# A change to a kernel

A Trainium2 kernel in raw Bass. Each change is traced through the code before it is run; then its result is given, and at the end why.

## The inputs

From the reference program:

~~~python
D_MODEL = 1024
BATCH = 1
SEQ = 512
DEPTH = 1
RMS_EPS = 1e-5
HG_EXPAND = 128
HG_HEADS = D_MODEL // HG_EXPAND
HG_DK = HG_EXPAND
HG_DV = D_MODEL // HG_HEADS
HG_FDIM = HG_HEADS * HG_DK
HG_VW = HG_HEADS * HG_DV
HG_CHUNK = 64
SWA_HEADS = 16
SWA_KV_HEADS = 4
SWA_GROUP = SWA_HEADS // SWA_KV_HEADS
SWA_HEAD_DIM = 64
SWA_QW = SWA_HEADS * SWA_HEAD_DIM
SWA_KW = SWA_KV_HEADS * SWA_HEAD_DIM
SWA_WINDOW = 128
SWA_BLOCK = 128
T5_BUCKETS = 32
T5_MAX_EXACT = 16
T5_MAX_DIST = 128
MEM_LEN = 256
XA_HEADS = 4
XA_HEAD_DIM = D_MODEL // XA_HEADS
N_EXPERTS = 32
TOP_K = 4
D_FF = D_MODEL
SWIGLU_ALPHA = 1.702
SWIGLU_LIMIT = 7.0
MOE_BLOCK = 128
IN_WIDTHS = (HG_FDIM, HG_FDIM, HG_VW, HG_VW, SWA_QW, SWA_KW, SWA_KW, D_MODEL, D_MODEL)
IN_COLS = sum(IN_WIDTHS)
kernel_name = 'hybrid_hgrn2_swa_sink_moe_block'
_drawn_inputs = setup_inputs
def setup_inputs(seed: int = 0) -> dict:
    key = jax.random.key(seed)
    ks = jax.random.split(key, 26)
    L, D, E = DEPTH, D_MODEL, N_EXPERTS
    def nrm(k, shape, scale):
        return scale * jax.random.normal(k, shape, jnp.float32)
    return {
        'x': nrm(ks[0], (BATCH, SEQ, D), 1.0),
        'mem': nrm(ks[1], (BATCH, MEM_LEN, D), 1.0),
        't5_table': nrm(ks[2], (T5_BUCKETS, SWA_HEADS), 0.5),
        'lb_logits': nrm(ks[3], (DEPTH + 1, HG_FDIM), 0.5),
        'norm_mix': 1.0 + nrm(ks[4], (L, D), 0.1),
        'w_in': nrm(ks[5], (L, D, IN_COLS), D ** -0.5),
        'b_gates': nrm(ks[6], (L, 2, D), 0.1),
        'hg_norm_gain': 1.0 + nrm(ks[7], (L, HG_DV), 0.1),
        'swa_sinks': nrm(ks[8], (L, SWA_HEADS), 0.5),
        'w_branch_a': nrm(ks[9], (L, HG_VW, D), HG_VW ** -0.5),
        'w_branch_b': nrm(ks[10], (L, SWA_QW, D), SWA_QW ** -0.5),
        'w_mix_out': nrm(ks[11], (L, D, D), D ** -0.5),
        'norm_xa': 1.0 + nrm(ks[12], (L, D), 0.1),
        'xa_w_q': nrm(ks[13], (L, D, XA_HEADS * XA_HEAD_DIM), D ** -0.5),
        'xa_w_k': nrm(ks[14], (L, D, XA_HEADS * XA_HEAD_DIM), D ** -0.5),
        'xa_w_v': nrm(ks[15], (L, D, XA_HEADS * XA_HEAD_DIM), D ** -0.5),
        'xa_w_o': nrm(ks[16], (L, XA_HEADS * XA_HEAD_DIM, D), (XA_HEADS * XA_HEAD_DIM) ** -0.5),
        'norm_ffn': 1.0 + nrm(ks[17], (L, D), 0.1),
        'w_router': nrm(ks[18], (L, D, E), D ** -0.5),
        'b_router': nrm(ks[19], (L, E), 0.01),
        'w_gate_up': nrm(ks[20], (L, E, D, 2 * D_FF), D ** -0.5),
        'b_gate_up': nrm(ks[21], (L, E, 2 * D_FF), 0.02),
        'w_down': nrm(ks[22], (L, E, D_FF, D), D_FF ** -0.5),
        'b_down': nrm(ks[23], (L, E, D), 0.02),
        'norm_final': 1.0 + nrm(ks[24], (D,), 0.1),
    }
def setup_inputs(seed=0):
    import zlib
    import numpy as np
    out = dict(_drawn_inputs(seed))
    spreads = {}
    factors = {'swa_sinks': 4.0, 'b_gate_up': 5.343, 'b_down': 6.09}
    for name, (base, spread) in spreads.items():
        noise = np.random.default_rng([zlib.crc32(name.encode()), seed]).standard_normal(out[name].shape)
        drawn = base * np.exp(spread * noise) if base else spread * noise
        out[name] = jnp.asarray(drawn.astype(out[name].dtype))
    for name, factor in factors.items():
        out[name] = (out[name] * factor).astype(out[name].dtype)
    return out
~~~

## The kernel

This version passes the check below. Parts that the changes do not touch are left out, as marked.

~~~python
import math
from contextlib import ExitStack
import numpy as np
import concourse.bass as bass
from concourse import mybir
P = 128
D = 1024
T = 512
NT = T // P
KD = D // P
MEM = 256
NM = MEM // P
HG_HEADS = 8
HG_PAIRS = HG_HEADS // 2
LEVELS = (64, 32, 16, 8, 4, 2, 1)
SWA_HEADS, SWA_KV, SWA_GROUP, SWA_HD = 16, 4, 4, 64
WINDOW = 128
T5_BUCKETS, T5_EXACT, T5_MAX = 32, 16, 128
XA_HEADS, XA_HD = 4, 256
E = 32
TOPK = 4
FF = 1024
EPS = 1e-5
ALPHA, LIMIT = 1.702, 7.0
NEG = -1e30
COL_Q, COL_F, COL_I, COL_G = 0, 1024, 2048, 3072
COL_SQ, COL_SK, COL_SV, COL_GA, COL_GB = 4096, 5120, 5376, 5632, 6656
MAXB = T * TOPK // P + E
SKIP = 4096
LINE = 384
SLOT = 2048
RING = 3
WPB = 12
F32, F32R, BF16 = mybir.dt.float32, mybir.dt.float32r, mybir.dt.bfloat16
I32, I8 = mybir.dt.int32, mybir.dt.int8
ALU = mybir.AluOpType
ACT = mybir.ActivationFunctionType
AX = mybir.AxisListType.X
N_V, N_HG, N_GA, N_SK, N_SV, N_SQ, N_GB, N_MX, N_XK, N_XV, N_XQ, N_WO = 0, 4, 16, 24, 25, 26, 30, 38, 42, 46, 50, 54
N_DENSE = 58
def proj_jobs():
    def pairs(n, name, first):
        return [((name, first + i), 2 * (n % 2) + i) for i in range(2)]
# ... lines 44 to 80 left out
def t5_bucket_of(dist):
    if dist < T5_EXACT:
        return dist
    f = np.float32
    large = T5_EXACT + int(np.log(f(dist) / f(T5_EXACT)) / f(math.log(T5_MAX / T5_EXACT)) * f(T5_BUCKETS - T5_EXACT))
    return min(large, T5_BUCKETS - 1)
def build(nc, x, mem, t5_table, lb_logits, norm_mix, w_in, b_gates, hg_norm_gain, swa_sinks, w_branch_a,
# ... lines 88 to 92 left out
    KB = 1024
    RAW, HI, LO = base, base + 24 * KB, base + 48 * KB
    H0 = base + 72 * KB
    O0 = H0 + 32 * KB
    V0 = O0 + 32 * KB
    U0 = V0 + 16 * KB
    S0 = U0 + 32 * KB
    C0 = S0 + 16 * KB
    def at(name, shape, dt, off):
        return nc.alloc_sbuf_tensor_at(name, [P] + list(shape), dt, offset=off)
    raw = [at(f"raw{i}", [SLOT], F32, RAW + i * 8 * KB) for i in range(RING)]
    whi = [at(f"whi{i}", [SLOT], F32R, HI + i * 8 * KB) for i in range(RING)]
    wlo = [at(f"wlo{i}", [SLOT], F32R, LO + i * 8 * KB) for i in range(RING)]
# ... lines 106 to 118 left out
    A = at("A", [T], F32, S0 + 4 * KB)
    ON = at("ON", [T], F32, S0 + 6 * KB)
    EG = at("EG", [T], F32, S0 + 8 * KB)
    KDt = at("KDt", [3 * P], F32, S0 + 10 * KB)
    KDT = at("KDT", [3 * P], F32, S0 + 10 * KB + 1536)
    ST = at("ST", [3 * P], F32, S0 + 13 * KB)
# ... lines 125 to 137 left out
    xg = at("xg", [D], F32, H0)
    xgT_hi, xgT_lo = at("xgT_hi", [KD, P], F32R, H0 + 4 * KB), at("xgT_lo", [KD, P], F32R, H0 + 8 * KB)
    act = at("act", [FF], F32, H0 + 12 * KB)
    glu = at("glu", [FF], F32, H0 + 16 * KB)
    sig = at("sig", [FF], F32, H0 + 20 * KB)
    aT_hi, aT_lo = at("aT_hi", [KD, P], F32R, H0 + 24 * KB), at("aT_lo", [KD, P], F32R, H0 + 28 * KB)
    ysb = at("ysb", [D], F32, O0)
    biasf = at("biasf", [3 * D], F32, U0)
    biasS = at("biasS", [3 * D], BF16, U0 + 12 * KB)
    r0 = U0 + 18 * KB
    gbc = at("gbc", [D], F32, r0)
    small = [r0 + 4 * KB]
    def sm(name, shape, dt=F32, where=small):
        n = int(np.prod(shape)) * {F32: 4, F32R: 4, I32: 4, BF16: 2, I8: 1}[dt]
        off = where[0]
        where[0] = off + (n + 31) // 32 * 32
        return at(name, shape, dt, off)
# ... lines 155 to 168 left out
    selt = sm("selt", [P], BF16); idx = sm("idx", [1], I32); idy = sm("idy", [1], I32); U_lt = sm("U_lt", [P], BF16)
# ... lines 170 to 176 left out
    def co(name, shape, dt=F32):
        return sm(name, shape, dt, cc)
    ident = co("ident", [P]); scan1 = co("scan1", [T])
# ... lines 180 to 184 left out
    gmark = co("gmark", [2]); mx = co("mx", [4]); mn = co("mn", [4]); es = co("es", [4]); dn = co("dn", [4]); rd = co("rd", [4])
    line = at("line", [LINE], F32, S0); t5T = at("t5T", [T5_BUCKETS], F32, S0 + 2 * KB)
    GATE = [at(f"gate{i}", [T], F32, S0 + (8 + 2 * i) * KB) for i in range(2)]
    assert cc[0] <= nc.sbuf_usable_end, cc[0] - nc.sbuf_usable_end
    ps = [ctx.enter_context(nc.psum_tensor(f"bank{i}", [P, 512], F32)) for i in range(8)]
    line_d = nc.dram_tensor("line_d", [SWA_HEADS, LINE], F32, kind="Internal").ap()
    lines_d = nc.dram_tensor("lines_d", [P, SWA_HEADS * LINE], F32, kind="Internal").ap()
    mark_d = nc.dram_tensor("mark_d", [1, 2], F32, kind="Internal").ap()
    h3_d = nc.dram_tensor("h3_d", [T, D], F32, kind="Internal").ap()
    y_d = nc.dram_tensor("y_d", [T * TOPK, D], F32, kind="Internal").ap()
    def sem(name):
        return ctx.enter_context(nc.semaphore(name))
# ... lines 197 to 205 left out
    res_in, rt_in, h3_out, bf_in = sem("res_in"), sem("rt_in"), sem("h3_out"), sem("bf_in")
# ... lines 207 to 221 left out
    xg_clear, idy_ready = sem("xg_clear"), sem("idy_ready")
# ... lines 223 to 226 left out
    h3g_ready, wr_hi_s, wr_ready, ex_in, ex_out = sem("h3g_ready"), sem("wr_hi_s"), sem("wr_ready"), sem("ex_in"), sem("ex_out")
    ch_ready, onehot, list_ready, biasS_ready, disp_const = (sem("ch_ready"), sem("onehot"), sem("list_ready"),
                                                             sem("biasS_ready"), sem("disp_const"))
    m_raw = [sem(f"m_raw{i}") for i in range(RING)]
    m_hid = [sem(f"m_hid{i}") for i in range(RING)]
    m_lod = [sem(f"m_lod{i}") for i in range(RING)]
    m_used = sem("m_used")
    idx_ready, xg_in, xgT_full, xgT_hi_r, xgT_ready = sem("idx_ready"), sem("xg_in"), sem("xgT_full"), sem("xgT_hi_r"), sem("xgT_ready")
    sel_ready, gmin, gsig, act_ready, aT_full, aT_hi_r, aT_ready = (sem("sel_ready"), sem("gmin"), sem("gsig"), sem("act_ready"),
                                                                    sem("aT_full"), sem("aT_hi_r"), sem("aT_ready"))
    glu_free, y_copied, y_out = sem("glu_free"), sem("y_copied"), sem("y_out")
# ... lines 238 to 242 left out
    for key, b in proj_jobs() + side_jobs():
        ordinal[key], bank_of[key] = seen[b], b
        seen[b] += 1
    def full(eng, key):
        eng.wait_ge(bank_full[bank_of[key]], full_at[key])
    full_at, fcount = {}, [0] * 8
    for key, b in proj_jobs() + side_jobs():
# ... lines 250 to 252 left out
    def opened(eng, key):
        if ordinal[key]:
            eng.wait_ge(bank_free[bank_of[key]], ordinal[key])
    def free(ins, key):
        ins.then_inc(bank_free[bank_of[key]], 1)
    def was_freed(eng, key):
        eng.wait_ge(bank_free[bank_of[key]], ordinal[key] + 1)
    def used(eng, n):
        eng.wait_ge(w_used, n + 1)
    class Chain:
        def __init__(self):
            self.n = {}
        def inc(self, ins, s):
            ins.then_inc(s, 1)
            self.n[id(s)] = self.n.get(id(s), 0) + 1
        def last(self, eng, s):
            eng.wait_ge(s, self.n[id(s)])
    W = w_in[0]
    def cols_slot(w, c0, n=256):
        return w.rearrange("(k p) c -> p k c", p=P)[:, :, c0:c0 + n]
    def half_slot(w, c, kh):
        return w.rearrange("(k p) c -> p k c", p=P)[:, 4 * kh:4 * kh + 4, 512 * c:512 * c + 512]
# ... lines 275 to 312 left out
        raw_at.append(so_far[n % RING])
    def h2(tile_, k, t):
        return tile_[:, k, t * P:(t + 1) * P]
    POOL_LO = (4, 9)
    def place(j):
        return (N_DENSE + j) % RING
    block = ctx.enter_context(nc.Block())
    @block.sync
    def _(sp):
# ... lines 322 to 324 left out
        for n in range(N_DENSE):
            if n >= RING:
                sp.wait_ge(lo_done[n % RING], n // RING)
            for dst, src in slot_loads(n, raw[n % RING][:]):
                sp.dma_start(dst, src).then_inc(raw_in[n % RING], 16)
            if n == RING:
                sp.wait_ge(line_in, 1)
# ... lines 332 to 335 left out
            if n == N_SK + 4:
# ... lines 337 to 339 left out
                for p_ in range(2):
                    src = bass.AP(lines_d.tensor, (8 * p_) * LINE + P - 1,
                                  [[SWA_HEADS * LINE - 1, P], [LINE, 8], [1, 256]])
                    sp.dma_start(bias[p_][:], src).then_inc(bias_in, 16)
            if n == N_GB + 2:
                sp.wait_ge(s_max, 16)
# ... lines 346 to 350 left out
        for t in range(NT):
            sp.wait_ge(h3g_ready, t + 1)
            sp.dma_start(hd[t], h3g[:, t, :]).then_inc(h3_out, 16)
        sp.wait_ge(list_ready, 1)
        nb = sp.value_load(nb_i[0:1, 0:1], min_val=1, max_val=MAXB - 1)
        for p_ in range(RING):
            sp.wait_ge(lo_done[p_], (N_DENSE - 1 - p_) // RING + 1)
        with sp.Fori(0, nb) as k:
            e = sp.value_load(bex_i[0:1, bass.ds(k, 1)], min_val=0, max_val=E - 1)
            gu = w_gate_up[0][bass.ds(e, 1)].rearrange("a (k p) c -> p (a k) c", p=P)
            dn_ = w_down[0][bass.ds(e, 1)].rearrange("a (k p) c -> p (a k) c", p=P)
            for j in range(WPB):
                sp.wait_ge(m_lod[place(j)], k * (WPB // RING) + j // RING + 1)
                if j < 8:
                    c, kh = divmod(j, 2)
                    col = (c % 2) * FF + (c // 2) * 512
                    src = gu[:, 4 * kh:4 * kh + 4, col:col + 512]
                else:
                    kh, oc = divmod(j - 8, 2)
                    src = dn_[:, 4 * kh:4 * kh + 4, oc * 512:oc * 512 + 512]
                sp.dma_start(raw[place(j)][:].rearrange("p (k c) -> p k c", c=512), src).then_inc(m_raw[place(j)], 16)
        sp.wait_ge(blocks_done, 1)
        yv = y_d.rearrange("(t p r) d -> t r p d", p=P, r=TOPK)
        for i in range(NT * TOPK):
            if i >= 8:
                sp.wait_ge(yg_used, i - 7)
            sp.dma_start(yg[i % 8][:], yv[i // TOPK, i % TOPK]).then_inc(yg_in[i % 8], 16)
        ot = out[0].rearrange("(t p) d -> t p d", p=P)
        for t in range(NT):
            sp.wait_ge(fin_ready, t + 1)
            sp.dma_start(ot[t], fin[:, t, :]).then_inc(out_done, 16)
        sp.wait_ge(out_done, 16 * NT)
        sp.wait_ge(h3_out, 16 * NT)
        sp.wait_ge(line_out, 16)
        sp.wait_ge(lines_out, 16)
    @block.gpsimd
    def _(pool):
        g = nc.gpsimd
        ck = Chain()
        def step(ins):
            ck.inc(ins, pool_step)
            ck.last(pool, pool_step)
# ... lines 393 to 408 left out
        def rstd_of(src, i, n, s, scale):
            step(g.tensor_scalar(rs[:, i:i + n], src, scale, EPS, ALU.mult, ALU.add))
            g.tensor_tensor(rs[:, i:i + n], rs[:, i:i + n], mhalf[:, i:i + n], ALU.pow).then_inc(s, 1)
        def norm(stage):
            for t in range(NT):
                pool.wait_ge(sumsq, NT * stage + t + 1)
                if stage:
                    pool.wait_ge(xn_ready, NT * (stage - 1) + t + 1)
                rstd_of(ss[:, t:t + 1], t, 1, rstd, 1.0 / D)
        norm(0)
        def hgrn(hp):
            for h in (2 * hp, 2 * hp + 1):
                b = h % 4
                G = hG[b]
                pool.wait_ge(G_ready, h + 1)
                for i, c in enumerate(LEVELS):
                    n = 7 * h + i
                    L = lev[n % 2]
# ... lines 427 to 451 left out
        def cast(a, b):
            step(g.tensor_copy(biasS[a:b, :], biasf[a:b, :]))
        def rest(a, b):
            step(g.tensor_tensor(biasf[a:b, :], biasf[a:b, :], biasS[a:b, :], ALU.subtract))
# ... lines 456 to 471 left out
        norm(2)
        pool.wait_ge(list_ready, 1)
        pool.wait_ge(h3_out, 16 * NT)
        nb = pool.value_load(nb_i[0:1, 0:1], min_val=1, max_val=MAXB - 1)
        def gather():
            g.indirect_dma_start(xg[:], None, h3_d, bass.IndirectOffsetOnAxis(ap=idx[:, 0:1], axis=0),
                                 bounds_check=T - 1, oob_is_err=False).then_inc(xg_in, 16)
        pool.dma_start(mark_d, gmark[0:1, :]).then_inc(y_out, 16)
        pool.wait_ge(idx_ready, 1)
        pool.wait_ge(xg_clear, 1)
        gather()
        with pool.Fori(0, nb) as k:
            pool.wait_ge(idx_ready, k + 2)
            pool.wait_ge(xgT_full, k * 2 + 2)
            g.tensor_tensor(gmark[:, 0:1], gmark[:, 0:1], gmark[:, 0:1], ALU.add)
            gather()
            for j in POOL_LO:
                p_ = place(j)
                pool.wait_ge(m_hid[p_], k * (WPB // RING) + j // RING + 1)
                g.tensor_tensor(wlo[p_][:], raw[p_][:], whi[p_][:].bitcast(F32), ALU.subtract).then_inc(m_lod[p_], 1)
            pool.wait_ge(idy_ready, k + 1)
            pool.wait_ge(y_copied, k * 2 + 4)
            g.tensor_tensor(gmark[:, 1:2], gmark[:, 1:2], gmark[:, 1:2], ALU.add)
            g.indirect_dma_start(y_d, bass.IndirectOffsetOnAxis(ap=idy[:, 0:1], axis=0), ysb[:], None,
                                 bounds_check=T * TOPK - 1, oob_is_err=False).then_inc(y_out, 16)
        for t in range(NT):
            pool.wait_ge(fin_sq, t + 1)
            rstd_of(ss[:, t:t + 1], t, 1, fin_rs, 1.0 / D)
    @block.scalar
    def _(act_):
        s = nc.scalar
        ck = Chain()
        def vec(dst, src, sm_=const_in):
            act_.dma_start(dst, src).then_inc(sm_, 16)
        vec(gain[0][:], norm_mix[0].rearrange("(k p) -> p k", p=P))
        vec(gain[1][:], norm_xa[0].rearrange("(k p) -> p k", p=P))
# ... lines 508 to 514 left out
        CONSTS = 16 * 10
        nxt = [0]
        def split_to(n):
            while nxt[0] <= min(n, N_DENSE - 1):
                m = nxt[0]
                nxt[0] += 1
                act_.wait_ge(raw_in[m % RING], raw_at[m])
                if m >= RING:
                    used(act_, m - RING)
                s.activation(whi[m % RING][:], raw[m % RING][:], ACT.Copy).then_inc(hi_done[m % RING], 1)
        def norm(stage, src, wait_src):
            for t in range(NT):
                wait_src(t)
                s.activation(xn[:, t, :], src[:, t, :], ACT.Square, accum_out=ss[:, t:t + 1]).then_inc(sumsq, 1)
        def to_hT(stage):
            for k in range(KD):
                full(act_, ("T", stage, k))
                s.activation(hT_hi[:, k, :], ps[bank_of[("T", stage, k)]][:], ACT.Copy,
                             scale=gain[stage][:, k:k + 1]).then_inc(hT_hi_ready, 1)
# ... lines 534 to 575 left out
        def x_part(h):
            was_freed(act_, ("X", h))
            s.activation(o_hi[:, h, :], ON[:], ACT.Copy).then_inc(o_hi_ready, 1)
            yield
        def advance(gen, n):
            for _ in range(n):
                next(gen, None)
# ... lines 583 to 684 left out
        def q_evac(h):
            split_to(N_XQ + h + 2)
            used(act_, N_XQ + h)
            for i in range(2):
                free(s.activation(qx[h % 2][:, i, :], ps[bank_of[("xq", 2 * h + i)]][:], ACT.Copy), ("xq", 2 * h + i))
# ... lines 690 to 711 left out
        for q in range(3):
            act_.dma_start(biasf[32 * q:32 * q + 32, 0:2 * FF], b_gate_up[0]).then_inc(bf_in, 16)
            act_.dma_start(biasf[32 * q:32 * q + 32, 2 * FF:3 * FF], b_down[0]).then_inc(bf_in, 16)
        act_.dma_start(gbc[:], bass.AP(norm_ffn.tensor, 0, [[0, P], [1, D]])).then_inc(rt_in, 16)
        act_.dma_start(wr[:], w_router[0].rearrange("(k p) e -> p k e", p=P)).then_inc(rt_in, 16)
        act_.dma_start(br[:], bass.AP(b_router.tensor, 0, [[0, P], [1, E]])).then_inc(rt_in, 16)
        norm(2, res, lambda t: was_freed(act_, ("wo", 1, t)))
        act_.wait_ge(rt_in, 48)
        s.activation(wr_hi[:], wr[:], ACT.Copy).then_inc(wr_hi_s, 1)
        to_hT(2)
        act_.wait_ge(ex_in, 1)
        s.activation(ex[:], ex[:], ACT.Exp).then_inc(ex_out, 1)
        act_.wait_ge(list_ready, 1)
        nb = act_.value_load(nb_i[0:1, 0:1], min_val=1, max_val=MAXB - 1)
        used(act_, N_DENSE - 1)
        def xg_hi(cnt):
            for q in range(2):
                act_.wait_ge(xgT_full, cnt + q + 1)
                s.activation(xgT_hi[:, 4 * q:4 * q + 4, :], ps[6 + q][:].rearrange("p (k t) -> p k t", k=4),
                             ACT.Copy).then_inc(xgT_hi_r, 1)
        xg_hi(0)
        act_.sem_inc(y_copied, 2)
        with act_.Fori(0, nb) as k:
            def hi(j):
                p_ = place(j)
                act_.wait_ge(m_raw[p_], k * (16 * WPB // RING) + 16 * (j // RING + 1))
                act_.wait_ge(m_used, k * WPB + j + 1)
                s.activation(whi[p_][:], raw[p_][:], ACT.Copy).then_inc(m_hid[p_], 1)
            for j in range(4):
                hi(j)
            for half in range(2):
                if half == 0:
                    hi(4), hi(5)
                else:
                    hi(8), hi(9)
                act_.wait_ge(gmin, k * 2 + half + 1)
                s.activation(sig[:, 512 * half:512 * half + 512], glu[:, 512 * half:512 * half + 512],
                             ACT.Sigmoid, scale=ALPHA).then_inc(gsig, 1)
                if half == 0:
                    hi(6)
                else:
                    hi(10)
                act_.wait_ge(aT_full, k * 2 + half + 1)
                s.activation(aT_hi[:, 4 * half:4 * half + 4, :], ps[6 + half][:].rearrange("p (k t) -> p k t", k=4),
                             ACT.Copy).then_inc(aT_hi_r, 1)
                if half == 0:
                    hi(7)
                else:
                    hi(11)
            xg_hi(k * 2 + 2)
            for oc in range(2):
                if oc == 0:
                    act_.wait_ge(y_out, k * 16 + 16)
                act_.wait_ge(m_used, k * WPB + 10 + oc + 1 + 3)
                s.activation(ysb[:, 512 * oc:512 * oc + 512], ps[4 + oc][:], ACT.Copy).then_inc(y_copied, 1)
        act_.wait_ge(y_out, nb * 16 + 16)
        act_.wait_ge(xg_in, nb * 16 + 16)
        act_.wait_ge(xgT_ready, nb * 2 + 2)
        act_.sem_inc(blocks_done, 1)
        act_.wait_ge(h3_out, 16 * NT)
        act_.dma_start(gfin[:], bass.AP(norm_final.tensor, 0, [[0, P], [1, D]])).then_inc(fin_in, 16)
        for t in range(NT):
            act_.wait_ge(yg_used, TOPK * (t + 1))
            s.activation(fin[:, t, :], res[:, t, :], ACT.Square, accum_out=ss[:, t:t + 1]).then_inc(fin_sq, 1)
    @block.vector
    def _(dve):
        v = nc.vector
        ck = Chain()
        def step(ins):
            ck.inc(ins, dve_step)
            ck.last(dve, dve_step)
        nxt = [0]
        def split_to(n):
            while nxt[0] <= min(n, N_DENSE - 1):
                m = nxt[0]
                nxt[0] += 1
                dve.wait_ge(hi_done[m % RING], m // RING + 1)
                v.tensor_tensor(wlo[m % RING][:], raw[m % RING][:], whi[m % RING][:].bitcast(F32),
                                ALU.subtract).then_inc(lo_done[m % RING], 1)
        def norm(stage, src):
            for t in range(NT):
                dve.wait_ge(rstd, NT * stage + t + 1)
                v.tensor_scalar(xn[:, t, :], src[:, t, :], rs[:, t:t + 1], None, ALU.mult).then_inc(xn_ready, 1)
        def to_hT(stage):
            for k in range(KD):
                key = ("T", stage, k)
                dve.wait_ge(hT_hi_ready, KD * stage + k + 1)
                ins = v.scalar_tensor_tensor(out=hT_lo[:, k, :], in0=ps[bank_of[key]][:], scalar=gain[stage][:, k:k + 1],
                                             in1=hT_hi[:, k, :].bitcast(F32), op0=ALU.mult, op1=ALU.subtract)
                free(ins, key)
# ... lines 802 to 822 left out
        def hgrn(hp):
            for h in (2 * hp, 2 * hp + 1):
# ... lines 825 to 832 left out
                for i, c in enumerate(LEVELS):
                    n = 7 * h + i
                    L = lev[n % 2]
# ... lines 836 to 873 left out
        def take(h, i):
            c = LEVELS[i]
            key = ("L", h, i + 1)
            full(dve, key)
            was_freed(dve, ("L", h, i))
            src = ps[bank_of[key]][:].rearrange("p (b c) -> p b c", c=2 * c)[:, :, c:2 * c]
            dst = A[:].rearrange("p (b c) -> p b c", c=2 * c)[:, :, c:2 * c]
            ins = v.copy_predicated(dst, lmask[:, i, :].rearrange("p (b c) -> p b c", c=c), src)
            free(ins, key)
        def x_part(h):
            full(dve, ("X", h))
            free(v.scalar_tensor_tensor(out=ON[:], in0=ps[7][:], scalar=hgain[:, 0:1], in1=hs[h % 4][:],
                                        op0=ALU.mult, op1=ALU.mult), ("X", h))
            dve.wait_ge(o_hi_ready, h + 1)
            v.tensor_tensor(o_lo[:, h, :], ON[:], o_hi[:, h, :].bitcast(F32), ALU.subtract).then_inc(o_ready, 1)
            yield
        def advance(gen, n):
            for _ in range(n):
                next(gen, None)
# ... lines 893 to 1006 left out
        def lo_out(h):
            for c in range(2):
                dve.wait_ge(xo_hi, 2 * h + c + 1)
                bk = 2 * (h % 2) + c
                free(v.tensor_tensor(o_lo[:, 2 * h + c, :], ps[bk][:], o_hi[:, 2 * h + c, :].bitcast(F32),
                                     ALU.subtract), ("xo", h, c))
# ... lines 1013 to 1041 left out
        ins = v.tensor_tensor(lg[:], lg3, br[:].rearrange("p (a e) -> p a e", a=1).to_broadcast([P, NT, E]), ALU.add)
# ... lines 1043 to 1046 left out
        def bc(ap2):
            return ap2.rearrange("p (t a) -> p t a", a=1).to_broadcast([P, NT, E])
# ... lines 1049 to 1104 left out
        step(v.tensor_scalar(selb[0:96, :], bex[0:96, :], pm[0:96, 0:1], None, ALU.is_equal))
        dve.wait_ge(list_mm, NT * TOPK)
        step(v.tensor_scalar(lists[:], ps[3][:, 0:2 * MAXB].rearrange("p (a b) -> p a b", a=2), -1.0, None, ALU.add))
        step(v.tensor_scalar(empty[:], lists[:], 0.0, float(SKIP), ALU.is_lt, ALU.mult))
# ... lines 1109 to 1111 left out
        dve.wait_ge(list_ready, 1)
        v.memset(xg[:], 0.0).then_inc(xg_clear, 1)
        v.tensor_copy(idx[:], lists_i[:, 0, 0:1]).then_inc(idx_ready, 1)
        nb = dve.value_load(nb_i[0:1, 0:1], min_val=1, max_val=MAXB - 1)
        for p_ in range(RING):
            dve.sem_inc(m_lod[p_], 1)
        def xg_lo(cnt_hi):
            for q in range(2):
                dve.wait_ge(xgT_hi_r, cnt_hi + q + 1)
                v.tensor_tensor(xgT_lo[:, 4 * q:4 * q + 4, :], ps[6 + q][:].rearrange("p (k t) -> p k t", k=4),
                                xgT_hi[:, 4 * q:4 * q + 4, :].bitcast(F32), ALU.subtract).then_inc(xgT_ready, 1)
        xg_lo(0)
        with dve.Fori(0, nb) as k:
            def lo(j):
                if j in POOL_LO:
                    return
                p_ = place(j)
                dve.wait_ge(m_hid[p_], k * (WPB // RING) + j // RING + 1)
                v.tensor_tensor(wlo[p_][:], raw[p_][:], whi[p_][:].bitcast(F32), ALU.subtract).then_inc(m_lod[p_], 1)
            v.tensor_copy(selt[0:96, :], selb[0:96, bass.ds(k, 1)].to_broadcast([96, P])).then_inc(sel_ready, 1)
            dve.wait_ge(xg_in, k * 16 + 16)
            v.tensor_copy(idx[:], lists_i[:, 0, bass.ds(k + 1, 1)]).then_inc(idx_ready, 1)
            dve.wait_ge(y_out, k * 16 + 16)
            v.tensor_copy(idy[:], lists_i[:, 1, bass.ds(k, 1)]).then_inc(idy_ready, 1)
            for j in range(4):
                lo(j)
            for half in range(2):
                hs_ = slice(512 * half, 512 * half + 512)
                j0 = 4 * half + 4
                lo(j0), lo(j0 + 1)
                dve.wait_ge(m_used, k * WPB + 4 * half + 2 + 3)
                v.tensor_scalar(glu[:, hs_], ps[2 * half][:], LIMIT, None, ALU.min).then_inc(gmin, 1)
                dve.wait_ge(m_used, k * WPB + 4 * half + 4 + 3)
                v.tensor_scalar(act[:, hs_], ps[2 * half + 1][:], LIMIT, -LIMIT, ALU.min, ALU.max).then_inc(glu_free, 1)
                dve.wait_ge(gmin, k * 2 + half + 1)
                dve.wait_ge(glu_free, k * 4 + 2 * half + 1)
                v.scalar_tensor_tensor(out=act[:, hs_], in0=act[:, hs_], scalar=1.0, in1=glu[:, hs_],
                                       op0=ALU.add, op1=ALU.mult).then_inc(glu_free, 1)
                dve.wait_ge(glu_free, k * 4 + 2 * half + 2)
                dve.wait_ge(gsig, k * 2 + half + 1)
                v.tensor_tensor(act[:, hs_], act[:, hs_], sig[:, hs_], ALU.mult).then_inc(act_ready, 1)
                lo(j0 + 2)
                dve.wait_ge(aT_hi_r, k * 2 + half + 1)
                v.tensor_tensor(aT_lo[:, 4 * half:4 * half + 4, :], ps[6 + half][:].rearrange("p (k t) -> p k t", k=4),
                                aT_hi[:, 4 * half:4 * half + 4, :].bitcast(F32), ALU.subtract).then_inc(aT_ready, 1)
                lo(j0 + 3)
            xg_lo(k * 2 + 2)
        for i in range(NT * TOPK):
            t, r = divmod(i, TOPK)
            dve.wait_ge(yg_in[i % 8], 16 * (i // 8 + 1))
            v.scalar_tensor_tensor(out=res[:, t, :], in0=yg[i % 8][:], scalar=GT[:, t, r:r + 1], in1=res[:, t, :],
# ... lines 1163 to 1170 left out
    def _(pe):
        mm = nc.tensor.matmul
        def slot_ready(n):
            pe.wait_ge(lo_done[n % RING], n // RING + 1)
        def three(out_, l_hi, l_lo, r_hi, r_lo, first, last):
            mm(out_, l_hi, r_hi, start=first, stop=False)
            mm(out_, l_hi, r_lo, start=False, stop=False)
            return mm(out_, l_lo, r_hi, start=False, stop=last)
# ... lines 1179 to 1183 left out
                    def wv(w):
                        return w[:].rearrange("p (k c) -> p k c", c=256)[:, k, i * P:(i + 1) * P]
# ... lines 1186 to 1192 left out
        def t_stat(n, kh, tiles, keys, l_hi, l_lo, before=None):
# ... lines 1194 to 1205 left out
        def transposes(stage):
            for k in range(KD):
                key = ("T", stage, k)
                opened(pe, key)
                for t in range(NT):
                    if k == 0:
                        pe.wait_ge(xn_ready, NT * stage + t + 1)
                    ins = nc.tensor.transpose(ps[bank_of[key]][:, t * P:(t + 1) * P], xn[:, t, k * P:(k + 1) * P], ident[:])
                ins.then_inc(bank_full[bank_of[key]], 1)
        def done(ins, key):
            ins.then_inc(bank_full[bank_of[key]], 1)
        def after_free(key):
            was_freed(pe, key)
# ... lines 1219 to 1225 left out
        def hgrn(hp):
            for h in (2 * hp, 2 * hp + 1):
# ... lines 1228 to 1237 left out
                for i, half in enumerate(LEVELS):
# ... lines 1239 to 1242 left out
                    L = lev[n % 2]
# ... lines 1244 to 1282 left out
        def x_part(h):
            key = ("X", h)
            opened(pe, key)
            after_free(("O", h))
            for c in range(NT):
                ins = nc.tensor.transpose(ps[7][:, c * P:(c + 1) * P], ON[:, c * P:(c + 1) * P], ident[:])
            done(ins, key)
            yield
# ... lines 1291 to 1293 left out
            def extra():
                next(filler, None)
                next(filler, None)
# ... lines 1297 to 1392 left out
        def scores(h):
            for i in range(2):
                after_free(("xq", 2 * h + i))
            for j in range(2):
                key = ("xs", h, j)
                opened(pe, key)
                for i in range(2):
                    t = 2 * j + i
                    for c in range(2):
                        ins = mm(ps[4 + j][:, MEM * i:MEM * i + MEM], qx[h % 2][:, c, t * P:(t + 1) * P], kx[:, 2 * h + c, :],
                                 start=(c == 0), stop=(c == 1))
                done(ins, key)
# ... lines 1405 to 1460 left out
        for i in range(NT * TOPK):
            pe.wait_ge(onehot, i + 1)
            mm(ps[3][:, 0:2 * MAXB], ohj[i % 2][:], ohb[i % 2][:].rearrange("p a b -> p (a b)"), start=(i == 0), stop=(i == NT * TOPK - 1)).then_inc(list_mm, 1)
        pe.wait_ge(list_ready, 1)
        pe.wait_ge(biasS_ready, 1)
        nb = pe.value_load(nb_i[0:1, 0:1], min_val=1, max_val=MAXB - 1)
        for k in range(4, KD):
            after_free(("T", 2, k))
        def xg_transposes():
            for q in range(2):
                for i in range(4):
                    kk = 4 * q + i
                    ins = nc.tensor.transpose(ps[6 + q][:, i * P:(i + 1) * P], xg[:, kk * P:(kk + 1) * P], ident[:])
                ins.then_inc(xgT_full, 1)
        pe.wait_ge(xg_in, 16)
        xg_transposes()
        for i in range(RING):
            pe.sem_inc(m_used, 1)
        pe.wait_ge(xgT_ready, 2)
        with pe.Fori(0, nb) as k:
            def act_transposes(half):
                pe.wait_ge(act_ready, k * 2 + half + 1)
                for i in range(4):
                    kk = 4 * half + i
                    ins = nc.tensor.transpose(ps[6 + half][:, i * P:(i + 1) * P], act[:, kk * P:(kk + 1) * P], ident[:])
                ins.then_inc(aT_full, 1)
            for j in range(WPB):
                p_ = place(j)
                if j < 8:
                    c, kh = divmod(j, 2)
                    bank, l_hi, l_lo, b0 = ps[c], xgT_hi, xgT_lo, (c % 2) * FF + (c // 2) * 512
# ... lines 1492 to 1494 left out
                if j == 0:
                    pe.wait_ge(sel_ready, k + 1)
                if j == 8:
                    pe.wait_ge(y_copied, k * 2 + 2)
                    pe.wait_ge(aT_ready, k * 2 + 1)
                if j == 10:
                    pe.wait_ge(aT_ready, k * 2 + 2)
                if kh == 0:
                    mm(bank[:], selt[0:96, :], biasS[0:96, b0:b0 + 512], start=True, stop=False)
                pe.wait_ge(m_lod[p_], k * (WPB // RING) + j // RING + 2)
                for i in range(4):
                    wv = [w[:].rearrange("p (k c) -> p k c", c=512)[:, i, :] for w in (whi[p_], wlo[p_])]
                    ins = three(bank[:], l_hi[:, 4 * kh + i, :], l_lo[:, 4 * kh + i, :], wv[0], wv[1], False,
                                kh == 1 and i == 3)
                ins.then_inc(m_used, 1)
                if j == 5:
                    act_transposes(0)
                if j == 9:
                    act_transposes(1)
                if j == 10:
                    pe.wait_ge(xg_in, k * 16 + 32)
                    xg_transposes()
            pe.wait_ge(xgT_ready, k * 2 + 4)
    ctx.close()
    return nc
_INS = ['x', 'mem', 't5_table', 'lb_logits', 'norm_mix', 'w_in', 'b_gates', 'hg_norm_gain', 'swa_sinks', 'w_branch_a',
        'w_branch_b', 'w_mix_out', 'norm_xa', 'xa_w_q', 'xa_w_k', 'xa_w_v', 'xa_w_o', 'norm_ffn', 'w_router',
        'b_router', 'w_gate_up', 'b_gate_up', 'w_down', 'b_down', 'norm_final']
def kernel(**inputs):
# ... lines 1524 to 1529 left out
    for name in _INS:
        a = _np.ascontiguousarray(inputs[name])
        arrays[f"in_{name}_dram"] = a
        args.append(nc.dram_tensor(f"in_{name}_dram", a.shape, _mybir.dt.from_np(a.dtype), kind="ExternalInput").ap())
    out = nc.dram_tensor("out_0_dram", (1, T, D), F32, kind="ExternalOutput").ap()
# ... lines 1535 to 1538 left out
~~~

## The check

Each version is built for the chip and then run in the instruction-level simulator with its race detector on. The run must end, and the outputs must be finite and agree with the reference within bounds. A version can fail by a data race, a semaphore race, a deadlock, NaN or inf, wrong values, a read of memory that it has not written, or a refusal by the build. The simulator fills memory that was never written with NaN and refuses most reads of bytes that still belong to an earlier tile.

## Change 1, to the kernel above

~~~diff
--- before.py
+++ after.py
@@ -30,6 +30,7 @@
 LINE = 384
 SLOT = 2048
 RING = 3
+M_RAW, M_HI, M_LO = 6, 4, 3
 WPB = 12
 F32, F32R, BF16 = mybir.dt.float32, mybir.dt.float32r, mybir.dt.bfloat16
 I32, I8 = mybir.dt.int32, mybir.dt.int8
@@ -142,6 +143,9 @@
     sig = at("sig", [FF], F32, H0 + 20 * KB)
     aT_hi, aT_lo = at("aT_hi", [KD, P], F32R, H0 + 24 * KB), at("aT_lo", [KD, P], F32R, H0 + 28 * KB)
     ysb = at("ysb", [D], F32, O0)
+    m_raw_at = raw + [at(f"raw{RING + i}", [SLOT], F32, O0 + 8 * (i + 1) * KB) for i in range(M_RAW - RING)]
+    m_hi_at = whi + [at(f"whi{RING}", [SLOT], F32R, U0)]
+    m_lo_at = wlo
     biasf = at("biasf", [3 * D], F32, U0)
     biasS = at("biasS", [3 * D], BF16, U0 + 12 * KB)
     r0 = U0 + 18 * KB
@@ -189,7 +193,6 @@
     ps = [ctx.enter_context(nc.psum_tensor(f"bank{i}", [P, 512], F32)) for i in range(8)]
     line_d = nc.dram_tensor("line_d", [SWA_HEADS, LINE], F32, kind="Internal").ap()
     lines_d = nc.dram_tensor("lines_d", [P, SWA_HEADS * LINE], F32, kind="Internal").ap()
-    mark_d = nc.dram_tensor("mark_d", [1, 2], F32, kind="Internal").ap()
     h3_d = nc.dram_tensor("h3_d", [T, D], F32, kind="Internal").ap()
     y_d = nc.dram_tensor("y_d", [T * TOPK, D], F32, kind="Internal").ap()
     def sem(name):
@@ -227,9 +230,9 @@
     h3g_ready, wr_hi_s, wr_ready, ex_in, ex_out = sem("h3g_ready"), sem("wr_hi_s"), sem("wr_ready"), sem("ex_in"), sem("ex_out")
     ch_ready, onehot, list_ready, biasS_ready, disp_const = (sem("ch_ready"), sem("onehot"), sem("list_ready"),
                                                              sem("biasS_ready"), sem("disp_const"))
-    m_raw = [sem(f"m_raw{i}") for i in range(RING)]
-    m_hid = [sem(f"m_hid{i}") for i in range(RING)]
-    m_lod = [sem(f"m_lod{i}") for i in range(RING)]
+    m_raw = [sem(f"m_raw{i}") for i in range(M_RAW)]
+    m_hid = sem("m_hid")
+    m_lod_v, m_lod_p = sem("m_lod_v"), sem("m_lod_p")
     m_used = sem("m_used")
     idx_ready, xg_in, xgT_full, xgT_hi_r, xgT_ready = sem("idx_ready"), sem("xg_in"), sem("xgT_full"), sem("xgT_hi_r"), sem("xgT_ready")
     sel_ready, gmin, gsig, act_ready, aT_full, aT_hi_r, aT_ready = (sem("sel_ready"), sem("gmin"), sem("gsig"), sem("act_ready"),
@@ -313,9 +316,27 @@
         raw_at.append(so_far[n % RING])
     def h2(tile_, k, t):
         return tile_[:, k, t * P:(t + 1) * P]
-    POOL_LO = (4, 9)
-    def place(j):
-        return (N_DENSE + j) % RING
+    POOL_LO = (5, 9)
+    def m_low(eng, k, j):
+        if j in POOL_LO:
+            eng.wait_ge(m_lod_p, k * len(POOL_LO) + POOL_LO.index(j) + 1 + len(POOL_LO))
+        else:
+            own = [i for i in range(WPB) if i not in POOL_LO]
+            eng.wait_ge(m_lod_v, k * len(own) + own.index(j) + 1 + len(own))
+    def m_low_before(eng, k, j):
+        i = (j - M_RAW) % WPB
+        if j >= M_RAW:
+            m_low(eng, k, i)
+        elif i in POOL_LO:
+            eng.wait_ge(m_lod_p, k * len(POOL_LO) + POOL_LO.index(i) + 1)
+        else:
+            own = [x for x in range(WPB) if x not in POOL_LO]
+            eng.wait_ge(m_lod_v, k * len(own) + own.index(i) + 1)
+    def make_low(eng, ops, k, j):
+        eng.wait_ge(m_hid, k * WPB + j + 1)
+        eng.wait_ge(m_used, k * WPB + j + 1 + M_HI - M_LO)
+        ops.tensor_tensor(m_lo_at[j % M_LO][:], m_raw_at[j % M_RAW][:], m_hi_at[j % M_HI][:].bitcast(F32),
+                          ALU.subtract).then_inc(m_lod_p if j in POOL_LO else m_lod_v, 1)
     block = ctx.enter_context(nc.Block())
     @block.sync
     def _(sp):
@@ -355,12 +376,13 @@
         nb = sp.value_load(nb_i[0:1, 0:1], min_val=1, max_val=MAXB - 1)
         for p_ in range(RING):
             sp.wait_ge(lo_done[p_], (N_DENSE - 1 - p_) // RING + 1)
+        sp.wait_ge(h3_out, 16 * NT)
         with sp.Fori(0, nb) as k:
             e = sp.value_load(bex_i[0:1, bass.ds(k, 1)], min_val=0, max_val=E - 1)
             gu = w_gate_up[0][bass.ds(e, 1)].rearrange("a (k p) c -> p (a k) c", p=P)
             dn_ = w_down[0][bass.ds(e, 1)].rearrange("a (k p) c -> p (a k) c", p=P)
             for j in range(WPB):
-                sp.wait_ge(m_lod[place(j)], k * (WPB // RING) + j // RING + 1)
+                m_low_before(sp, k, j)
                 if j < 8:
                     c, kh = divmod(j, 2)
                     col = (c % 2) * FF + (c // 2) * 512
@@ -368,7 +390,7 @@
                 else:
                     kh, oc = divmod(j - 8, 2)
                     src = dn_[:, 4 * kh:4 * kh + 4, oc * 512:oc * 512 + 512]
-                sp.dma_start(raw[place(j)][:].rearrange("p (k c) -> p k c", c=512), src).then_inc(m_raw[place(j)], 16)
+                sp.dma_start(m_raw_at[j % M_RAW][:].rearrange("p (k c) -> p k c", c=512), src).then_inc(m_raw[j % M_RAW], 16)
         sp.wait_ge(blocks_done, 1)
         yv = y_d.rearrange("(t p r) d -> t r p d", p=P, r=TOPK)
         for i in range(NT * TOPK):
@@ -476,24 +498,29 @@
         def gather():
             g.indirect_dma_start(xg[:], None, h3_d, bass.IndirectOffsetOnAxis(ap=idx[:, 0:1], axis=0),
                                  bounds_check=T - 1, oob_is_err=False).then_inc(xg_in, 16)
-        pool.dma_start(mark_d, gmark[0:1, :]).then_inc(y_out, 16)
+        def scatter():
+            g.indirect_dma_start(y_d, bass.IndirectOffsetOnAxis(ap=idy[:, 0:1], axis=0), ysb[:], None,
+                                 bounds_check=T * TOPK - 1, oob_is_err=False).then_inc(y_out, 16)
         pool.wait_ge(idx_ready, 1)
         pool.wait_ge(xg_clear, 1)
         gather()
+        own = len(POOL_LO)
+        pool.sem_inc(m_lod_p, own)
         with pool.Fori(0, nb) as k:
             pool.wait_ge(idx_ready, k + 2)
             pool.wait_ge(xgT_full, k * 2 + 2)
             g.tensor_tensor(gmark[:, 0:1], gmark[:, 0:1], gmark[:, 0:1], ALU.add)
             gather()
+            pool.wait_ge(idy_ready, k + 1)
+            pool.wait_ge(y_copied, k * 2 + 2)
+            g.tensor_tensor(gmark[:, 1:2], gmark[:, 1:2], gmark[:, 1:2], ALU.add)
+            scatter()
             for j in POOL_LO:
-                p_ = place(j)
-                pool.wait_ge(m_hid[p_], k * (WPB // RING) + j // RING + 1)
-                g.tensor_tensor(wlo[p_][:], raw[p_][:], whi[p_][:].bitcast(F32), ALU.subtract).then_inc(m_lod[p_], 1)
-            pool.wait_ge(idy_ready, k + 1)
-            pool.wait_ge(y_copied, k * 2 + 4)
-            g.tensor_tensor(gmark[:, 1:2], gmark[:, 1:2], gmark[:, 1:2], ALU.add)
-            g.indirect_dma_start(y_d, bass.IndirectOffsetOnAxis(ap=idy[:, 0:1], axis=0), ysb[:], None,
-                                 bounds_check=T * TOPK - 1, oob_is_err=False).then_inc(y_out, 16)
+                make_low(pool, g, k, j)
+        pool.wait_ge(idy_ready, nb + 1)
+        pool.wait_ge(y_copied, nb * 2 + 2)
+        g.tensor_tensor(gmark[:, 1:2], gmark[:, 1:2], gmark[:, 1:2], ALU.add)
+        scatter()
         for t in range(NT):
             pool.wait_ge(fin_sq, t + 1)
             rstd_of(ss[:, t:t + 1], t, 1, fin_rs, 1.0 / D)
@@ -724,46 +751,45 @@
         act_.wait_ge(list_ready, 1)
         nb = act_.value_load(nb_i[0:1, 0:1], min_val=1, max_val=MAXB - 1)
         used(act_, N_DENSE - 1)
+        act_.wait_ge(biasS_ready, 1)
         def xg_hi(cnt):
             for q in range(2):
                 act_.wait_ge(xgT_full, cnt + q + 1)
-                s.activation(xgT_hi[:, 4 * q:4 * q + 4, :], ps[6 + q][:].rearrange("p (k t) -> p k t", k=4),
+                s.activation(xgT_hi[:, 4 * q:4 * q + 4, :], ps[q][:].rearrange("p (k t) -> p k t", k=4),
                              ACT.Copy).then_inc(xgT_hi_r, 1)
+        def y_copies(k):
+            act_.wait_ge(idy_ready, k + 1)
+            for oc in range(2):
+                act_.wait_ge(m_used, k * WPB + M_HI - 1 + oc)
+                s.activation(ysb[:, 512 * oc:512 * oc + 512], ps[4 + oc][:], ACT.Copy).then_inc(y_copied, 1)
         xg_hi(0)
-        act_.sem_inc(y_copied, 2)
         with act_.Fori(0, nb) as k:
-            def hi(j):
-                p_ = place(j)
-                act_.wait_ge(m_raw[p_], k * (16 * WPB // RING) + 16 * (j // RING + 1))
-                act_.wait_ge(m_used, k * WPB + j + 1)
-                s.activation(whi[p_][:], raw[p_][:], ACT.Copy).then_inc(m_hid[p_], 1)
-            for j in range(4):
-                hi(j)
-            for half in range(2):
-                if half == 0:
-                    hi(4), hi(5)
-                else:
-                    hi(8), hi(9)
+            def hi(*js):
+                for j in js:
+                    act_.wait_ge(m_raw[j % M_RAW], k * (16 * WPB // M_RAW) + 16 * (j // M_RAW + 1))
+                    act_.wait_ge(m_used, k * WPB + j + 1)
+                    s.activation(m_hi_at[j % M_HI][:], m_raw_at[j % M_RAW][:], ACT.Copy).then_inc(m_hid, 1)
+            def gate(half):
                 act_.wait_ge(gmin, k * 2 + half + 1)
                 s.activation(sig[:, 512 * half:512 * half + 512], glu[:, 512 * half:512 * half + 512],
                              ACT.Sigmoid, scale=ALPHA).then_inc(gsig, 1)
-                if half == 0:
-                    hi(6)
-                else:
-                    hi(10)
+            def aT(half):
                 act_.wait_ge(aT_full, k * 2 + half + 1)
                 s.activation(aT_hi[:, 4 * half:4 * half + 4, :], ps[6 + half][:].rearrange("p (k t) -> p k t", k=4),
                              ACT.Copy).then_inc(aT_hi_r, 1)
-                if half == 0:
-                    hi(7)
-                else:
-                    hi(11)
+            hi(0, 1)
+            y_copies(k)
+            hi(2, 3, 4)
+            gate(0)
+            hi(5, 6)
+            aT(0)
+            hi(7, 8)
+            gate(1)
+            hi(9, 10)
+            aT(1)
             xg_hi(k * 2 + 2)
-            for oc in range(2):
-                if oc == 0:
-                    act_.wait_ge(y_out, k * 16 + 16)
-                act_.wait_ge(m_used, k * WPB + 10 + oc + 1 + 3)
-                s.activation(ysb[:, 512 * oc:512 * oc + 512], ps[4 + oc][:], ACT.Copy).then_inc(y_copied, 1)
+            hi(11)
+        y_copies(nb)
         act_.wait_ge(y_out, nb * 16 + 16)
         act_.wait_ge(xg_in, nb * 16 + 16)
         act_.wait_ge(xgT_ready, nb * 2 + 2)
@@ -1113,35 +1139,25 @@
         v.memset(xg[:], 0.0).then_inc(xg_clear, 1)
         v.tensor_copy(idx[:], lists_i[:, 0, 0:1]).then_inc(idx_ready, 1)
         nb = dve.value_load(nb_i[0:1, 0:1], min_val=1, max_val=MAXB - 1)
-        for p_ in range(RING):
-            dve.sem_inc(m_lod[p_], 1)
+        v.memset(idy[:], SKIP).then_inc(idy_ready, 1)
+        dve.sem_inc(m_lod_v, WPB - len(POOL_LO))
         def xg_lo(cnt_hi):
             for q in range(2):
                 dve.wait_ge(xgT_hi_r, cnt_hi + q + 1)
-                v.tensor_tensor(xgT_lo[:, 4 * q:4 * q + 4, :], ps[6 + q][:].rearrange("p (k t) -> p k t", k=4),
+                v.tensor_tensor(xgT_lo[:, 4 * q:4 * q + 4, :], ps[q][:].rearrange("p (k t) -> p k t", k=4),
                                 xgT_hi[:, 4 * q:4 * q + 4, :].bitcast(F32), ALU.subtract).then_inc(xgT_ready, 1)
         xg_lo(0)
         with dve.Fori(0, nb) as k:
-            def lo(j):
-                if j in POOL_LO:
-                    return
-                p_ = place(j)
-                dve.wait_ge(m_hid[p_], k * (WPB // RING) + j // RING + 1)
-                v.tensor_tensor(wlo[p_][:], raw[p_][:], whi[p_][:].bitcast(F32), ALU.subtract).then_inc(m_lod[p_], 1)
-            v.tensor_copy(selt[0:96, :], selb[0:96, bass.ds(k, 1)].to_broadcast([96, P])).then_inc(sel_ready, 1)
-            dve.wait_ge(xg_in, k * 16 + 16)
-            v.tensor_copy(idx[:], lists_i[:, 0, bass.ds(k + 1, 1)]).then_inc(idx_ready, 1)
-            dve.wait_ge(y_out, k * 16 + 16)
-            v.tensor_copy(idy[:], lists_i[:, 1, bass.ds(k, 1)]).then_inc(idy_ready, 1)
-            for j in range(4):
-                lo(j)
-            for half in range(2):
+            def lo(*js):
+                for j in js:
+                    make_low(dve, v, k, j)
+            def glu_min(half):
                 hs_ = slice(512 * half, 512 * half + 512)
-                j0 = 4 * half + 4
-                lo(j0), lo(j0 + 1)
-                dve.wait_ge(m_used, k * WPB + 4 * half + 2 + 3)
+                dve.wait_ge(m_used, k * WPB + 4 * half + 2 + M_HI)
                 v.tensor_scalar(glu[:, hs_], ps[2 * half][:], LIMIT, None, ALU.min).then_inc(gmin, 1)
-                dve.wait_ge(m_used, k * WPB + 4 * half + 4 + 3)
+            def swiglu(half):
+                hs_ = slice(512 * half, 512 * half + 512)
+                dve.wait_ge(m_used, k * WPB + 4 * half + 4 + M_HI)
                 v.tensor_scalar(act[:, hs_], ps[2 * half + 1][:], LIMIT, -LIMIT, ALU.min, ALU.max).then_inc(glu_free, 1)
                 dve.wait_ge(gmin, k * 2 + half + 1)
                 dve.wait_ge(glu_free, k * 4 + 2 * half + 1)
@@ -1150,12 +1166,31 @@
                 dve.wait_ge(glu_free, k * 4 + 2 * half + 2)
                 dve.wait_ge(gsig, k * 2 + half + 1)
                 v.tensor_tensor(act[:, hs_], act[:, hs_], sig[:, hs_], ALU.mult).then_inc(act_ready, 1)
-                lo(j0 + 2)
+            def aT(half):
                 dve.wait_ge(aT_hi_r, k * 2 + half + 1)
                 v.tensor_tensor(aT_lo[:, 4 * half:4 * half + 4, :], ps[6 + half][:].rearrange("p (k t) -> p k t", k=4),
                                 aT_hi[:, 4 * half:4 * half + 4, :].bitcast(F32), ALU.subtract).then_inc(aT_ready, 1)
-                lo(j0 + 3)
+            lo(0)
+            dve.wait_ge(m_used, k * WPB + M_HI - 2)
+            v.tensor_copy(selt[0:96, :], selb[0:96, bass.ds(k, 1)].to_broadcast([96, P])).then_inc(sel_ready, 1)
+            dve.wait_ge(xg_in, k * 16 + 16)
+            v.tensor_copy(idx[:], lists_i[:, 0, bass.ds(k + 1, 1)]).then_inc(idx_ready, 1)
+            lo(1, 2, 3)
+            glu_min(0)
+            lo(4)
+            swiglu(0)
+            lo(6)
+            aT(0)
+            lo(7)
+            glu_min(1)
+            dve.wait_ge(y_out, k * 16 + 16)
+            v.tensor_copy(idy[:], lists_i[:, 1, bass.ds(k, 1)]).then_inc(idy_ready, 1)
+            lo(8)
+            swiglu(1)
+            aT(1)
+            lo(10)
             xg_lo(k * 2 + 2)
+            lo(11)
         for i in range(NT * TOPK):
             t, r = divmod(i, TOPK)
             dve.wait_ge(yg_in[i % 8], 16 * (i // 8 + 1))
@@ -1470,12 +1505,11 @@
             for q in range(2):
                 for i in range(4):
                     kk = 4 * q + i
-                    ins = nc.tensor.transpose(ps[6 + q][:, i * P:(i + 1) * P], xg[:, kk * P:(kk + 1) * P], ident[:])
+                    ins = nc.tensor.transpose(ps[q][:, i * P:(i + 1) * P], xg[:, kk * P:(kk + 1) * P], ident[:])
                 ins.then_inc(xgT_full, 1)
         pe.wait_ge(xg_in, 16)
         xg_transposes()
-        for i in range(RING):
-            pe.sem_inc(m_used, 1)
+        pe.sem_inc(m_used, M_HI)
         pe.wait_ge(xgT_ready, 2)
         with pe.Fori(0, nb) as k:
             def act_transposes(half):
@@ -1485,7 +1519,6 @@
                     ins = nc.tensor.transpose(ps[6 + half][:, i * P:(i + 1) * P], act[:, kk * P:(kk + 1) * P], ident[:])
                 ins.then_inc(aT_full, 1)
             for j in range(WPB):
-                p_ = place(j)
                 if j < 8:
                     c, kh = divmod(j, 2)
                     bank, l_hi, l_lo, b0 = ps[c], xgT_hi, xgT_lo, (c % 2) * FF + (c // 2) * 512
@@ -1501,17 +1534,16 @@
                     pe.wait_ge(aT_ready, k * 2 + 2)
                 if kh == 0:
                     mm(bank[:], selt[0:96, :], biasS[0:96, b0:b0 + 512], start=True, stop=False)
-                pe.wait_ge(m_lod[p_], k * (WPB // RING) + j // RING + 2)
+                m_low(pe, k, j)
+                wv = [w[:].rearrange("p (k c) -> p k c", c=512) for w in (m_hi_at[j % M_HI], m_lo_at[j % M_LO])]
                 for i in range(4):
-                    wv = [w[:].rearrange("p (k c) -> p k c", c=512)[:, i, :] for w in (whi[p_], wlo[p_])]
-                    ins = three(bank[:], l_hi[:, 4 * kh + i, :], l_lo[:, 4 * kh + i, :], wv[0], wv[1], False,
-                                kh == 1 and i == 3)
+                    ins = three(bank[:], l_hi[:, 4 * kh + i, :], l_lo[:, 4 * kh + i, :], wv[0][:, i, :], wv[1][:, i, :],
+                                False, kh == 1 and i == 3)
                 ins.then_inc(m_used, 1)
                 if j == 5:
                     act_transposes(0)
-                if j == 9:
+                if j == 8:
                     act_transposes(1)
-                if j == 10:
                     pe.wait_ge(xg_in, k * 16 + 32)
                     xg_transposes()
             pe.wait_ge(xgT_ready, k * 2 + 4)
~~~

### Trace

1. The diff in order.
 - Constants M_RAW, M_HI, M_LO = 6, 4, 3.
 - SBUF: raw3..raw5 at O0+8, +16, +24 KB; whi3 at U0 (8 KB).
 - mark_d removed. m_hid becomes one semaphore; m_lod splits into m_lod_v and m_lod_p; m_raw grows to six.
 - Helpers m_low, m_low_before, make_low; POOL_LO = (5, 9).
 - SP: wait on h3_out; the ring loads use m_low_before.
 - Pool: the scatter moves one trip later, with a final one after the loop.
 - ACT: wait on biasS_ready; y_copies, hi, gate, aT; xg_hi reads ps[0], ps[1].
 - DVE: idy memset, m_lod_v credit, new order, xg_lo on ps[0], ps[1].
 - PE: xg transposes into ps[0], ps[1] after j == 8; m_used credit 4.

2. Space. O0 is 32 KB: ysb fills O0..O0+4, and raw3..5 fill O0+8..O0+32, ending exactly at V0. whi3 fills U0..U0+8 over biasf (U0..U0+12); biasS starts at U0+12. No total grows by SBUF bytes; small constants do not change. Do the new tiles overlay live data? biasf is read by Pool's cast and rest; ACT waits for biasS_ready before the loop, and hi(3) is the first write of whi3. The increment of biasS_ready is in left-out Pool lines, but PE already takes that count of 1 as the finished biasS. If rest's later casts precede it, biasf is finished.

3. The O0 region: SP waits h3_out = 64, suggesting that h3g lies there. h3g's readers include the four DMAs (h3_out). Attention-era o_hi/o_lo tiles at O0 precede norm 2. Whether h3g is read elsewhere lies in left-out lines; list_ready follows routing, which consumes the normed data.

4. Low counts. Own list is 0,1,2,3,4,6,7,8,10,11: ten. DVE credit 10, Pool credit 2. m_low(k=0, j=0) waits m_lod_v >= 11, the first DVE low. j=5 waits m_lod_p >= 3. m_low_before(0, 0): i = 6, own index 5, waits m_lod_v >= 6, met by the credit 10. j=3: i=9, m_lod_p >= 2, met. j=5: i=11, v >= 10, met. For k=1, j=0: v >= 16, the sixth real low, j=6 of trip 0. Right. j=6 in trip 0: low 0, v >= 11, right. j=11: low 5, p >= 3. The raw slot is also read by ACT hi, which low follows through m_hid. Closed.

5. Semaphore race on the credits: sem_inc by 10 on DVE precedes its own then_inc values, and only DVE increments m_lod_v. The same holds for Pool and m_lod_p, and for PE's m_used. Are increments by an engine's sem_inc and its later instructions ordered? The later instructions have waits that follow in the sequencer; the previous code had the same mixture on m_lod with sem_inc(1). A sequencer increment follows dispatch, so sem_inc comes before later ones; before it there are no increments on these names. Closed.

6. m_used credit 4: after job n, m_used = n+5. hi(j) waits n+1: job n-4 done has value n+1. Right for four whi slots. make_low waits m_used >= n+1+1 = n+2: job n-3 done has n-3+5 = n+2. Right for three wlo slots. For n=0, it needs 2, met by 4. In the loop ACT writes whi3, and whi0..2 after used(N_DENSE-1). glu_min(0) waits 12k+6, job 1 done: right. swiglu(0) waits 12k+8, job 3. glu_min(1): 12k+10, job 5; swiglu(1): 12, job 7. DVE selt waits 12k+2+... = 12k+M_HI-2 = 12k+2. The last reader of selt in trip k-1 is the start matmul of job 9 (j=8 has kh=0, oc=0; j=9 has divmod(1,2) = kh 0, oc 1). Job 12k-3 done gives 12k+2. Right; jobs 10, 11 have kh=1.

7. y banks. Jobs 8, 10 use bank 4 and jobs 9, 11 bank 5 by the down divmod. y_copies(k) waits 12k+3 for oc=0: job 12k-2 (j=10) gives 12k+3; oc=1 needs 12k+4, j=11. Right. At k=0 values 3 and 4 are met by the credit, so ps[4] and ps[5] are read with stale contents. Their last users in the earlier phases are ("T", 2, k); PE waits after_free for k=4..7 of stage 2 before its loop, but does ACT order with the last PE writes there? ACT runs xg_hi(0) first, after PE's xgT_full, which PE issues after those after_free waits. The banks are therefore written and freed. Every bank has been written by attention and transposes, so nothing is unwritten, and values are finite. ysb thus holds finite data.

8. The first scatter uses idy = SKIP = 4096 > 2047, out of bounds on every row, so skipped with oob_is_err False; y_out still gets 16. Is ysb at O0 free at y_copies(0)? h3g may cover O0, and h3_out is waited for by Pool before the gather, whose xg_in leads to xgT_full, which ACT waited for. Closed. y_d rows are all written by trips 0..nb-1: idy set in trip k is block k, scattered in trip k+1, and the last after the loop.

9. idy counts. Memset gives 1; trip k gives k+2. Pool's trip k waits k+1: memset at 0. y_copied >= 2k+2 with y_copies(k) giving 2k+2. DVE overwrites idy in trip k after y_out >= 16k+16, the scatter of trip k. Right. Is memset of I32 idy with SKIP legal? 4096 is exact in fp32. ACT's y_copies(k) waits idy_ready k+1, which DVE issues after y_out 16k: that makes ysb free of scatter k-1. Right for WAR. The final pool waits nb+1 and 2nb+2 match y_copies(nb). ACT's final y_out is nb*16+16: nb+1 scatters. Right. The values nb+1 and nb*2+2 are register expressions already of the kind used in ACT's tail.

10. PE j==8 waits y_copied >= 2k+2: now y_copies(k) of block k-1, before bank 4 is overwritten; bank 5 is covered too. For k=0 the stale copies finish first. Right.

11. xg transposes in banks 0, 1 after j=8 in trip k. Readers: glu_min(0) reads ps[0], swiglu(0) reads ps[1]. PE at j=8 waited aT_ready 2k+1, DVE's aT(0), which comes after swiglu(0) in DVE order. But DVE increments on completion and the engine is FIFO; aT(0)'s completion follows earlier ones. Is this enough for the race detector? swiglu(0)'s third operation waits glu_free 4k+2, and act_ready reaches PE for act_transposes(0), covering ps[0] and ps[1] explicitly. Closed. act_transposes(1) is at j=8: it waits act_ready 2k+2. DVE swiglu(1) waits job 7, and needs gsig of gate(1).
 The next trip's j=0 opens bank 0: PE waits xgT_ready 2k+4 at trip end, after DVE xg_lo, which follows ACT's hi. Closed.
 xgT_hi overwritten by ACT xg_hi(2k+2) after xgT_full 2k+3: its readers, jobs 0..7 on PE, precede the transposes in order. xgT_lo likewise.

12. Initial ps[0], ps[1] at xg_transposes(): who last used them? Stage-2 transposes T occupy banks under bank_of; PE waits after_free for k=4..7 only. The old code used 6, 7 for these. Banks 0..3 receive jobs after xgT_ready 2 previously; ps[3] holds lists, read by DVE before list_ready. PE has waited list_ready, which follows DVE's reads of logits and ps[3]; stage-2 lo reads are by DVE and earlier too, and hT_hi reads by ACT precede hT_hi_ready.

13. act_transposes(1) writes ps[7], aT(0) uses ps[6]; previously the xg transposes shared 6 and 7, now only act. act_transposes(0) of trip k+1 rewrites ps[6] after aT_ready of trip k was met at j=8. ps[7] is after j=10's wait. Good. act itself: the DVE rewrites act[0:512] in trip k+1 after m_used of job 3 of that trip, later than the transposes of trip k on PE. Good. aT_hi(0) rewritten in trip k+1 after aT_full, after trip k's jobs 8, 9 and 10, 11 in PE order.

14. Deadlock walk, trip k.
 ACT hi(0,1): need jobs 12k-4, -3 done. y_copies needs jobs 12k-2, -1: PE job 11 needs low(11), which needs hi(11), issued at the end of trip k-1. DVE lo(11) comes after xg_lo, needing xg_hi, issued before hi(11). Fine.
 ACT hi(2,3,4): hi(4) needs job 0: lo(0), selt. DVE selt, then xg_in 16k+16 (gather k), then lo 1,2,3 requiring m_used up to job 0. glu_min(0) needs job 1.
 ACT gate(0) needs gmin; DVE lo(4) needs hi(4), job 1. swiglu(0) needs job 3 and gsig. ACT hi(5,6) need jobs 1, 2. Pool low(5): Pool first waits idx_ready k+2 and xgT_full 2k+2, gather, idy_ready k+1, y_copied 2k+2: all met early. make_low(5) needs job 2.
 DVE lo(6) needs hi(6), job 3. PE j=5 then act_transposes(0), needing swiglu(0): jobs 0..3 only. Good. ACT aT(0) needs aT_full after j=5; DVE aT(0) follows. PE j=6 needs lo(6), issued earlier. j=7 needs lo(7), hi(7) needs job 3; fine.
 ACT hi(8) needs job 4. gate(1) needs glu_min(1), job 5. DVE y_out 16k+16 is scatter k, issued. lo(8) needs job 5. swiglu(1) needs job 7.
 PE j=8 then act_transposes(1), xg transposes need gather k+1, issued. ACT hi(9,10) need jobs 5, 6; Pool low(9) job 6. aT(1), DVE lo(10) needs job 7; xg; hi(11) job 7. PE job 9 needs Pool. No cycle.

15. Gather k+1 overwrites xg: Pool waits xgT_full 2k+2, given at trip k-1's j=8 transposes. idx k+2 is from DVE after xg_in 16k+16, so idx is safe. At k=0 the initial transposes give 2. Good.

16. aT(1) on DVE and the bank pair: PE writing ps[4]/ps[5] while ACT reads them: j=8's wait closes it. The bias matmul of job 8 follows this wait; that of job 9 also. Removed ACT y_out wait is replaced by idy_ready through DVE; y_out 16k+16 wait in DVE trip k guards scatter k before idy k+2, so y_copies(k+1) is ordered.

17. SP tail: raw3..5 reuse versus yg tiles at left-out addresses; blocks_done follows ACT's xgT_ready 2nb+2 and y_out. yg may overlay raw or whi; y_copies(nb) waits job 12nb-1, which ends all PE reads, and through m_low all low reads. Closed. gbc and fin are unchanged.

18. Weighing: the riskiest new access is y_copies(0), reading stale ps[4] and ps[5] and writing ysb; xg_hi(0)'s xgT_full wait and the SKIP row index close it, and PE's y_copied wait at j == 8 protects the banks. Residual risk lies in the hidden layout of O0 and the last reader of biasf. The forecast is a pass.

Verdict before the run: it passes the check (chance of passing: 80 in 100).

### Result

The version passed the check.

## Why change 1 passed

A near version deadlocked:

~~~text
DeadlockException: Deadlock detected!
simulate(): machine quiescent with 38 timeline(s) still parked — deadlock:
  core 0 I-2019: parked on SemWait { wait: SyncWait { sync_type: semaphore, id: 229, ant_name: Some("gmin"), wait_mode: sem_ge_reg, wait_value: None, wait_reg: Some("Activation_tmp_2016") }, receive_overhead_ns: 8 }
  core 0 I-3805: parked on SemWait { wait: SyncWait { sync_type: semaphore, id: 219, ant_name: Some("m_hid"), wait_mode: sem_ge_reg, wait_value: None, wait_reg: Some("DVE_tmp_3791") }, receive_overhead_ns: 11 }
[cut]
~~~

From that version to this one:

~~~diff
--- before.py
+++ after.py
@@ -784,7 +784,7 @@
             hi(5, 6)
             aT(0)
-            hi(7)
+            hi(7, 8)
             gate(1)
-            hi(8, 9, 10)
+            hi(9, 10)
             aT(1)
             xg_hi(k * 2 + 2)
@@ -1152,8 +1152,10 @@
                 for j in js:
                     make_low(dve, v, k, j)
-            def swiglu(half):
+            def glu_min(half):
                 hs_ = slice(512 * half, 512 * half + 512)
                 dve.wait_ge(m_used, k * WPB + 4 * half + 2 + M_HI)
                 v.tensor_scalar(glu[:, hs_], ps[2 * half][:], LIMIT, None, ALU.min).then_inc(gmin, 1)
+            def swiglu(half):
+                hs_ = slice(512 * half, 512 * half + 512)
                 dve.wait_ge(m_used, k * WPB + 4 * half + 4 + M_HI)
                 v.tensor_scalar(act[:, hs_], ps[2 * half + 1][:], LIMIT, -LIMIT, ALU.min, ALU.max).then_inc(glu_free, 1)
@@ -1174,9 +1176,12 @@
             dve.wait_ge(xg_in, k * 16 + 16)
             v.tensor_copy(idx[:], lists_i[:, 0, bass.ds(k + 1, 1)]).then_inc(idx_ready, 1)
-            lo(1, 2, 3, 4)
+            lo(1, 2, 3)
+            glu_min(0)
+            lo(4)
             swiglu(0)
             lo(6)
             aT(0)
             lo(7)
+            glu_min(1)
             dve.wait_ge(y_out, k * 16 + 16)
             v.tensor_copy(idy[:], lists_i[:, 1, bass.ds(k, 1)]).then_inc(idy_ready, 1)
~~~

The tightest place is the order in which ACT and DVE serve each other around the second gate. ACT runs `hi(7, 8)` then `gate(1)`, which waits `gmin` at k * 2 + 2. DVE runs `lo(7)`, `glu_min(1)`, the idy copy, `lo(8)`, then `swiglu(1)`.

In the near version ACT ran `hi(7)`, `gate(1)`, `hi(8, 9, 10)`. DVE met `lo(8)` before `swiglu(1)`, and the only `gmin` increment for half 1 stood inside `swiglu(1)`. So `gate(1)` needed an increment behind `lo(8)`. In turn `lo(8)` waited `m_hid` at k * WPB + 9, which only `hi(8)` behind `gate(1)` gives. In trip 0 that is `gmin` 1 against 2 and `m_hid` 8 against 9. The message shows I-2019 on `gmin` with an Activation register and I-3805 on `m_hid` with a DVE register. It prints no values, so job 8 comes from the code.

Two edits each break this cycle by the code: `hi(8)` ahead of `gate(1)`, and `glu_min(1)` ahead of `lo(8)`. Either alone is not run. Of the PE's jobs `hi(8)` needs only up to job 4 and `glu_min(1)` only up to job 5, and neither depends on job 8. The rule is from the code: each engine's stream meets its waits in order.

On a chip. No chip run of this version is shown, and a pass in the simulator leaves that open.

The trace in hindsight. The forecast was right. Step 14 decided it: it walks both streams and places `hi(8)` before `gate(1)` and `glu_min(1)` before `lo(8)`, with job needs 4 and 5, which recount correctly. It records for `lo(8)` only job 5 and leaves out its `m_hid` wait on `hi(8)`, the edge that closed the near version's cycle.



Steps 2, 3, 7, 12 and 17 rested partly on left-out lines: the end of `rest`, the place of `h3g`, the last users and finite contents of the banks, and the place of `yg`. The pass settles for the simulator that these gave no reported fault. Step 5 leaned partly on the earlier code's mixture of `sem_inc` and `then_inc`.

To carry over. When work is reordered on two engines that feed each other through semaphores, list for each wait the increment that meets it. Check that this increment does not stand behind an instruction that itself needs something issued after the wait, as `gmin` stood behind `lo(8)` here.
